# A change to a kernel

A Trainium2 kernel in Tile. Each change is traced through the code before it is run; then its result is given, and at the end why.

## The inputs

From the reference program:

~~~python
D_MODEL = 1024
BATCH = 1
SEQ = 512
DEPTH = 1
D_MIX = 2 * D_MODEL
D_ML = D_MIX // 2
N_ML_HEADS = 4
ML_HEAD_DIM = D_ML // N_ML_HEADS
QK_CONV = 4
ML_CHUNK = 128
D_CV = D_MIX - D_ML
CV_KERNEL = 31
N_IN = 2 * D_ML + D_ML + D_ML + 2 * N_ML_HEADS + 2 * D_CV
D_FF = ((8 * D_MODEL // 3 + 127) // 128) * 128
FFN_KERNEL = 3
N_MOD = 6
EPS = 1e-6
DEPTH_2 = 2
CHUNK = 64
Q_BLOCK = 128
N_MIXERS = 2
FOX_HEADS = 16
FOX_HEAD_DIM = D_MODEL // FOX_HEADS
HGRN_EXPAND = 128
HGRN_HEADS = D_MODEL // HGRN_EXPAND
HGRN_HEAD_DIM = HGRN_EXPAND
D_FF_2 = -(-8 * D_MODEL // (3 * 256)) * 256
N_FOX = (DEPTH_2 + 1) // 2
N_HGRN = DEPTH_2 // 2
_drawn_inputs = setup_inputs
def setup_inputs(seed=0):
    out = dict(first_inputs(seed))
    for name, value in second_inputs(seed + 1).items():
        if name != "x":
            out[name + "_2"] = value
    return out
def setup_inputs(seed=0):
    import zlib
    import numpy as np
    out = dict(_drawn_inputs(seed))
    spreads = {}
    factors = {'qk_conv_b': 8.0,
     'igate_b': 200.0,
     'cv_ln_b': 4.023,
     'ffn_conv_b': 3.252,
     'hgrn_gnorm_2': 133.042}
    for name, (base, spread) in spreads.items():
        noise = np.random.default_rng([zlib.crc32(name.encode()), seed]).standard_normal(out[name].shape)
        drawn = base * np.exp(spread * noise) if base else spread * noise
        out[name] = __import__('jax').numpy.asarray(drawn.astype(out[name].dtype))
    for name, factor in factors.items():
        out[name] = (out[name] * factor).astype(out[name].dtype)
    return out
~~~

## The kernel

This version passes the check below. Parts that the changes do not touch are left out, as marked.

~~~python
from contextlib import contextmanager
import numpy as np
import concourse.bass as bass
import concourse.tile as tile
from concourse import mybir
from concourse.masks import make_identity
F32 = mybir.dt.float32
F32R = mybir.dt.float32r
U8 = mybir.dt.uint8
AF = mybir.ActivationFunctionType
ALU = mybir.AluOpType
PSUM = bass.MemoryType.PSUM
T = 512
HALVES = (slice(0, 256), slice(256, 512))
D = 1024
KB = 8
# ... lines 17 to 22 left out
_PCOLS = [
    ("c", 8), ("ada_b", 48), ("mix_pre_g", 8), ("mix_post_g", 8), ("ffn_pre_g", 8),
# ... lines 25 to 28 left out
PCOL = {}
# ... lines 30 to 38 left out
def units(w, starts):
    kb = w.shape[0] // 128
    u = np.stack([w[:, s:s + 128].reshape(kb, 128, 128).transpose(1, 0, 2) for s in starts])
    return np.ascontiguousarray(u).reshape(len(starts), 128, kb * 128)
def units_tok(w, start):
    u = []
    for g in range(4):
        blk = w[:, start + g * 256:start + (g + 1) * 256].reshape(2, 4, 128, 256)
        u.append(blk.transpose(0, 2, 1, 3).reshape(2, 128, 1024))
# ... lines 48 to 50 left out
def layout(inp):
    g = {k: np.asarray(v) for k, v in inp.items()}
    out = {}
    out["xT"] = np.ascontiguousarray(g["x"][0].reshape(T, KB, 128).transpose(2, 1, 0)).reshape(128, KB * T)
# ... lines 55 to 59 left out
    put("ada_b", cols(g["ada_b"]))
    for n in ("mix_pre_g", "mix_post_g", "ffn_pre_g", "ffn_post_g", "ml_norm_g", "cv_dw_b", "cv_ln_g",
# ... lines 62 to 71 left out
    a = g["ada_w"][0].reshape(KB, 128, 6, 8, 128)
    out["ada0"] = np.ascontiguousarray(a[:, :, 0:2].transpose(3, 1, 0, 2, 4)).reshape(8, 128, 2048)
    out["ada1"] = np.ascontiguousarray(a[:, :, 2:].reshape(KB, 128, 8, 512).transpose(2, 1, 0, 3)).reshape(8, 128, 4096)
    w = g["w_in"][0]
    out["wgate"] = np.ascontiguousarray(w[:, 4096:4104].reshape(KB, 128, 8).transpose(1, 0, 2)).reshape(128, 64)
# ... lines 77 to 84 left out
    def ffn(tag, up, down, first, second):
        out["up" + tag] = units(up, [s for j in range(FFB) for s in (first + 128 * j, second + 128 * j)])
        for i, (c0, n) in enumerate(CHUNKS):
            out["dn%s%d" % (tag, i)] = units(down[c0 * 128:(c0 + n) * 128], seq(0, 8))
    ffn("a", g["ffn_up"][0], g["ffn_down"][0], FFB * 128, 0)
    for i, tag in enumerate("bc"):
        ffn(tag, g["ffn_w_in_2"][i], g["ffn_w_out_2"][i], 0, FFB * 128)
    w = g["fox_w_in_2"][0]
    out["wff"] = np.ascontiguousarray(w[:, 3072:].reshape(KB, 128, FOXH).transpose(1, 0, 2)).reshape(128, 8 * FOXH)
# ... lines 94 to 101 left out
    return out
class Weights:
    def __init__(self, k, names):
        self.k = k
        self.src = [(n, u) for n, order in names for u in order]
        self.raw = []
        self.done = self.taken = 0
        self.ready = []
    def load(self, upto):
        k = self.k
        while len(self.raw) < min(upto, len(self.src)):
            n, u = self.src[len(self.raw)]
            ap = k.A[n]
            t = k.wp.tile([128, 1024], F32, name="w", tag="w", bufs=k.bufs["w"])[:, 0:ap.shape[2]]
            k.nc.sync.dma_start(t, ap[u])
            self.raw.append(t)
    def split(self, upto):
        k, nc = self.k, self.k.nc
        while self.done < min(upto, len(self.src)):
            self.load(self.done + 1)
            raw = self.raw[self.done]
            size = raw.shape[1]
            wh = k.wp.tile([128, 1024], F32R, name="wh", tag="wh", bufs=k.bufs["wh"])[:, 0:size]
            nc.scalar.copy(wh, raw)
            wl = k.wp.tile([128, 1024], F32R, name="wl", tag="wl", bufs=k.bufs["wl"])[:, 0:size]
# ... lines 127 to 132 stand in the diff
            self.load(self.taken + 1 + self.k.load_ahead)
        self.taken += 1
# ... lines 135 to 140 stand in the diff
        self.ss = k.blk("ss")
    def square(self, m, hf):
        k = self.k
        c = slice(0, T) if hf is None else HALVES[hf]
        if m == KB - 1:
            self.last[hf] = k.tmp(shape=[128, 256])
            k.nc.scalar.activation(self.last[hf], self.y[m][:, c], AF.Square)
        else:
            k.square_acc(self.ss[:, c], self.y[m][:, c], m == 0)
    def r(self, hf):
        return self.k.rms(self.ss[:, HALVES[hf]], D, [self.last[hf]])
class Norm:
    def __init__(self, k, g, gn, name=None):
        self.k, self.g, self.gn, self.name = k, g, gn, name
        self.U, self.rb, self.n, self.done = [], {}, [0, 0], set()
        self.ss, self.last, self.box = None, {}, {"r": {}}
    def chain(self, out, hf):
        k = self.k
        yield
        r = out.r(hf)
        yield
        self.out = out
        self.rb[hf] = k.bcast(r)
        while self.n[hf] < KB:
            yield
            self.upto(self.n[hf] + 1, hf)
    def upto(self, n, hf):
        while self.n[hf] < min(n, KB):
            self.block(self.n[hf], hf)
            self.n[hf] += 1
            if self.n[hf] == KB:
                self.k.sides.append(self.pre(hf))
    def block(self, j, hf):
        k, nc, c = self.k, self.k.nc, HALVES[hf]
        x, s = k.X[j][:, c], self.gn[:, j:j + 1]
        k.residual(x, self.out.y[j][:, c], self.rb[hf], self.g[:, j:j + 1])
        if len(self.U) <= j:
            self.U.append((k.blk("U", F32R), k.blk("U", F32R)))
        hi, lo = self.U[j][0][:, c], self.U[j][1][:, c]
        nc.scalar.activation(hi, x, AF.Copy, scale=s)
        k.V.scalar_tensor_tensor(lo, x, s, hi.bitcast(F32), op0=ALU.mult, op1=ALU.subtract)
        if self.ss is None:
            self.ss = k.blk("ss")
        if j == KB - 1:
            self.last[hf] = k.tmp(shape=[128, 256])
            nc.scalar.activation(self.last[hf], x, AF.Square)
        else:
            k.square_acc(self.ss[:, c], x, j == 0)
    def pre(self, hf):
        k, c = self.k, HALVES[hf]
        yield
        r = self.box["r"][hf] = k.rms(self.ss[:, c], D, [self.last[hf]])
        yield
        if "rb" not in self.box:
            self.box["rb"] = k.blk("rb")
        k.nc.scalar.copy(self.box["rb"][:, c], k.bcast(r))
        self.done.add(hf)
    def get(self, kb, hf):
        k = self.k
        while hf not in self.rb:
            k.slot()
        self.upto(kb + 2, hf)
        return self.U[kb]
    def finish(self):
        while len(self.done) < 2:
            self.k.slot()
        if self.name:
            self.k.dump(self.name, self.k.X)
class ModNorm:
    box = None
    def __init__(self, k, g, gain, shift):
        self.k, self.g, self.gain, self.shift = k, g, gain, shift
        self.U, self.rb, self.n, self.ss = [], {}, [0, 0], None
    def chain(self, out, hf):
# ... lines 215 to 218 left out
        rb = k.bcast(r)
        if self.ss is None:
            self.ss = k.blk("ss")
        for j in range(KB):
            x = k.X[j][:, c]
            k.residual(x, out.y[j][:, c], rb, self.g[:, j:j + 1])
            if j == KB - 1:
                last = k.tmp(shape=[128, 256])
                k.nc.scalar.activation(last, x, AF.Square)
            else:
                k.square_acc(self.ss[:, c], x, j == 0)
# ... lines 230 to 232 left out
        r = k.rms(self.ss[:, c], D, [last])
        yield
        rb = k.tmp(shape=[128, 256])
        k.nc.scalar.copy(rb, k.bcast(r))
        self.rb[hf] = rb
    def get(self, kb, hf):
        k, c = self.k, HALVES[hf]
        while hf not in self.rb:
            k.slot()
        while self.n[hf] < min(kb + 2, KB):
            j = self.n[hf]
            t = k.tmp(shape=[128, 256])
            k.V.tensor_mul(t, k.X[j][:, c], self.rb[hf])
            k.V.tensor_scalar(t, t, self.gain[:, j:j + 1], self.shift[:, j:j + 1], op0=ALU.mult, op1=ALU.add)
            if len(self.U) <= j:
                self.U.append((k.blk("U", F32R), k.blk("U", F32R)))
            hi, lo = self.U[j][0][:, c], self.U[j][1][:, c]
            k.nc.scalar.copy(hi, t)
            k.V.tensor_sub(lo, t, hi.bitcast(F32))
            self.n[hf] += 1
        return self.U[kb]
    def finish(self):
        self.k.dump("x1", self.k.X)
class Final:
    def __init__(self, k, g):
        self.k, self.g = k, g
    def chain(self, out, hf):
# ... lines 260 to 263 left out
        rb = k.bcast(r)
        o = k.out.rearrange("p (k t) -> p k t", k=KB)
        for j in range(KB):
            x = k.X[j][:, c]
            k.residual(x, out.y[j][:, c], rb, self.g[:, j:j + 1])
            k.nc.sync.dma_start(o[:, j, c], x)
class Kernel:
    def __init__(self, tc, A, out, dump=None, stop=None):
        self.tc, self.nc, self.A, self.out = tc, tc.nc, A, out
        self.dump_fn, self.stop = dump, stop
        self.V, self.PE = self.nc.vector, self.nc.tensor
        self.load_ahead = 5
        self.posts, self.sides = [], []
        self.waiting = []
        self.maxside, self.rate, self.credit = 2, 1.0, 0.0
    def dump(self, name, tiles):
        if self.dump_fn:
            self.dump_fn(self, name, tiles)
    def blk(self, tag, dt=F32, shape=None):
        return self.bp.tile(shape or [128, T], dt, name=tag, tag=tag, bufs=self.bufs[tag])
    def tmp(self, dt=F32, shape=None):
        return self.blk("t", dt, shape)
    def mm(self, shape=None):
        return self.pp.tile(shape or [128, T], F32, name="mm", tag="mm", bufs=4)
    def ax(self, shape=None):
        return self.pp.tile(shape or [128, T], F32, name="ax", tag="ax", bufs=4)
    def small(self, shape, dt=F32, tag="sm", bufs=6):
        return self.sp.tile(shape, dt, name=tag, tag=tag, bufs=bufs)
    def const(self, shape, name, dt=F32):
        return self.cp.tile(shape, dt, name=name, tag=name)
    def p(self, name, i=0, n=1):
        o, _ = PCOL[name]
        return self.par[:, o + i:o + i + n]
    def post(self, fn, lag=1):
        self.posts.append([lag, fn])
    def slot(self):
        for e in self.posts:
            e[0] -= 1
        while self.posts and self.posts[0][0] < 0:
            self.posts.pop(0)[1]()
        while self.waiting and len(self.sides) < self.maxside:
            self.sides.append(self.waiting.pop(0))
        self.credit += self.rate
        while self.credit >= 1.0:
            self.credit -= 1.0
            for g in list(self.sides):
                if next(g, self) is self:
                    self.sides.remove(g)
            while self.waiting and len(self.sides) < self.maxside:
                self.sides.append(self.waiting.pop(0))
    def fill(self, gen, late=1000000):
        p = self.tc.cur_priority
        self.tc.cur_priority = p + late
        for _ in gen:
            pass
        self.tc.cur_priority = p
    def side(self, gen):
        self.waiting.append(gen)
    def flush_posts(self):
        while self.posts:
            self.posts.pop(0)[1]()
    def drain(self):
        while self.sides or self.waiting:
            self.credit = 0.0
            self.slot()
        self.flush_posts()
    def mm3(self, ps, lhs, rhs, start, stop):
        (lh, ll), (rh, rl) = lhs, rhs
        mm = self.PE.matmul
        mm(ps, lh, rh, start=start, stop=False)
        mm(ps, lh, rl, start=False, stop=False)
        mm(ps, ll, rh, start=False, stop=stop)
    def unit(self, U, evac, lag=1):
        wh, wl = self.W.take()
        ps = self.mm()
        kb = wh.shape[1]
        for k in range(kb):
            self.mm3(ps, (wh[:, k], wl[:, k]), U[k], k == 0, k == kb - 1)
            if k in (2, 5) or k == kb - 1:
                if k == kb - 1:
                    self.post(lambda: evac(ps), lag)
                self.slot()
    def unit_tok(self, U, evac, lag=1):
        ws = [self.W.take(256), self.W.take(256)]
        mm = self.PE.matmul
        for tb in range(4):
            ts = slice(tb * 128, (tb + 1) * 128)
            ps = self.mm([128, 256])
            for k in range(KB):
                wh, wl = ws[k // 4]
                lh, ll = U[k][0][:, ts], U[k][1][:, ts]
                mm(ps, lh, wh[:, k % 4], start=k == 0, stop=False)
                mm(ps, lh, wl[:, k % 4], start=False, stop=False)
                mm(ps, ll, wh[:, k % 4], start=False, stop=k == 7)
                if k in (3, 7):
# ... lines 359 to 371 stand in the diff
                for ps, ev in zip(pss, evacs):
                    self.post(lambda ps=ps, ev=ev: ev(ps), 0)
            self.slot()
    def group_halves(self, norm, evacs, extra=None):
        n = len(evacs)
        ws = [self.W.take(ahead=n if i == 0 else 0, load=i == 0) for i in range(n)]
        pss = [self.mm() for _ in range(n)]
        for hf, c in enumerate(HALVES):
            if hf == 0:
                key = lambda q: (q[0] + 2 * (q[1] == n - 1), q[1])
            else:
                key = lambda q: q if q[0] < 5 else (5 + q[1], q[0])
            seen = -1
            for e, (k, i) in enumerate(sorted(((k, i) for k in range(KB) for i in range(n)), key=key)):
                U = norm.get(k, hf)
                if k > seen:
                    seen = k
                    if extra:
                        extra(k, (U[0][:, c], U[1][:, c]), c)
                self.mm3(pss[i][:, c], (ws[i][0][:, k], ws[i][1][:, k]), (U[0][:, c], U[1][:, c]), k == 0, k == KB - 1)
                if e % n == n - 1:
                    self.slot()
        norm.finish()
        for ps, ev in zip(pss, evacs):
            self.post(lambda ps=ps, ev=ev: ev(ps), 0)
        self.slot()
    def tail(self, F, out, evac, nxt, done=4):
        kb, n = len(F), KB - done
        ws = [self.W.take(ahead=n - 1 if i == 0 else 0, load=i == 0) for i in range(n)]
        pss = [self.mm() for _ in range(n)]
        for hf, c in enumerate(HALVES):
            for i, ((wh, wl), ps) in enumerate(zip(ws, pss)):
                for k in range(kb):
                    self.mm3(ps[:, c], (wh[:, k], wl[:, k]), (F[k][0][:, c], F[k][1][:, c]), k == 0, k == kb - 1)
                    if k == kb - 1:
                        self.post(lambda ps=ps, i=i, hf=hf: evac(done + i, ps, hf), 0 if i == n - 1 else 1)
                    if k in (kb // 2 - 1, kb - 1):
                        self.slot()
            self.sides.append(nxt.chain(out, hf))
    def col_sums(self, ps, ss, more=()):
        src, n = [ss, *more], ps.shape[1]
        for i, a in enumerate(src):
            for tb in range(n):
                self.PE.matmul(ps[:, tb], a[:, tb * 128:(tb + 1) * 128], self.ones[:, 0:ps.shape[2]],
                               start=i == 0 and tb == 0, stop=i == len(src) - 1 and tb == n - 1)
    def rpow(self, v):
        r = self.small([128, v.shape[1]], tag="r")
        self.nc.gpsimd.tensor_tensor(r, v, self.neghalf[:, 0:v.shape[1]], op=ALU.pow)
        return r
    def bcast(self, r):
        n = r.shape[1]
        ps = self.ax([128, n * 128])
        for tb in range(n):
            self.PE.transpose(ps[:, tb * 128:(tb + 1) * 128], r[:, tb:tb + 1].to_broadcast([128, 128]), self.ident)
        return ps
    def rms(self, ss, n, more=()):
        tbs = ss.shape[1] // 128
        ps = self.ax([128, tbs, 128])
        self.col_sums(ps, ss, more)
        v = self.small([128, tbs], tag="v")
        self.V.tensor_scalar(v, ps[:, :, 0], 1.0 / n, EPS, op0=ALU.mult, op1=ALU.add)
        return self.rpow(v)
    def square_acc(self, ss, src, first):
        nc = self.nc
        if first:
            nc.scalar.activation(ss, src, AF.Square)
        else:
            sq = self.tmp(shape=list(src.shape))
            nc.scalar.activation(sq, src, AF.Square)
            self.V.tensor_add(ss, ss, sq)
    def hilo(self, src, tag, tag2=None):
        nc = self.nc
        hi, lo = self.blk(tag, F32R), self.blk(tag2 or tag, F32R)
        nc.scalar.copy(hi, src)
        self.V.tensor_sub(lo, src, hi.bitcast(F32))
        return hi, lo
    def setup(self):
# ... lines 449 to 455 left out
        self.ones = self.const([128, 128], "ones")
        self.V.memset(self.ones, 1.0)
        self.neghalf = self.const([128, 16], "neghalf")
        self.V.memset(self.neghalf, -0.5)
    def load_x(self):
        X = []
        src = self.A["xT"].rearrange("p (k t) -> p k t", k=KB)
        for k in range(KB):
            t = self.blk("X")
            self.nc.sync.dma_start(t, src[:, k])
            X.append(t)
        return X
    def rows_hilo(self, src, tag):
        n = src.shape[0]
        hi, lo = self.blk(tag, F32R, [n, T]), self.blk(tag, F32R, [n, T])
        self.nc.scalar.copy(hi, src)
        self.V.tensor_sub(lo, src, hi.bitcast(F32))
        return hi, lo
    def row_bcast(self, rows, h):
        hi, lo = rows
        n = hi.shape[0]
        ps = self.ax()
        sel = self.identr[0:n, h:h + 1].to_broadcast([n, 128])
        self.PE.matmul(ps, sel, hi, start=True, stop=False)
        self.PE.matmul(ps, sel, lo, start=False, stop=True)
        return ps
    def ada_load(self, j):
        raw = [self.blk("H") for _ in range(4)]
# ... lines 484 to 503 stand in the diff
            t = self.blk(tag)
            self.nc.sync.dma_start(t, self.A["ada1"][i][:, k * 512:(k + 1) * 512])
            raws.append(t)
        acc = self.blk(tag2)
        def work():
            for k in range(KB):
                src = raws[k]
                if k == 0:
                    self.V.tensor_scalar(acc, src, self.cs[:, 0:1], None, op0=ALU.mult)
                else:
                    self.V.scalar_tensor_tensor(acc, src, self.cs[:, k:k + 1], acc, op0=ALU.mult, op1=ALU.add)
                yield
        def fin():
            ps = self.ax([128, 4, 128])
            self.col_sums(ps, acc)
# ... lines 519 to 532 stand in the diff
        nc.scalar.activation(th, half_c, AF.Tanh)
        self.cs = self.const([128, 8], "cs")
        self.V.scalar_tensor_tensor(self.cs, th, 1.0, half_c, op0=ALU.add, op1=ALU.mult)
# ... lines 536 to 572 stand in the diff
        def ev_gt(j):
            def f(ps):
                th_[j] = self.tmp()
                nc.scalar.activation(th_[j], ps, AF.Tanh, scale=0.5)
            return f
        def conv(j):
            y = self.blk("Y")
            nc.scalar.activation(y, G[j], AF.Identity, scale=cvw[:, 240 + j:241 + j], bias=self.p("cv_dw_b", j))
            yield
            for s in range(1, CVK):
                w = (30 - s) * 8 + j
                self.V.scalar_tensor_tensor(y[:, s:], G[j][:, :T - s], cvw[:, w:w + 1], y[:, s:],
                                            op0=ALU.mult, op1=ALU.add)
                yield
            Y.append(y)
            if j == 1:
                ysum.append(self.blk("ss"))
                self.V.tensor_add(ysum[0], Y[0], Y[1])
            elif j > 1:
                self.V.tensor_add(ysum[0], ysum[0], y)
        ysum = []
        mod = self.const([128, 32], "mod")
        fins = []
        def ev_a(j):
            def f(ps):
                g = self.blk("G")
                self.V.scalar_tensor_tensor(g, th_.pop(j), 1.0, ps, op0=ALU.add, op1=ALU.mult)
# ... lines 600 to 608 stand in the diff
                fins.append(self.ada_part(mod, j // 2 - 2, "H", "H"))
        V = [[self.blk("X") for _ in range(2)] for _ in range(4)]
        H = [None] * 8
        qk, tho = {}, {}
        def ev_qk(h, i):
            def f(ps):
                blk = (i // 2) * 8 + h * 2 + i % 2
                w = lambda j: self.p("qk_conv_w", j * 16 + blk)
                t = self.tmp()
                nc.scalar.activation(t, ps, AF.Identity, scale=w(3), bias=self.p("qk_conv_b", blk))
                for s in range(1, 4):
                    self.V.scalar_tensor_tensor(t[:, s:], ps[:, :T - s], w(3 - s), t[:, s:], op0=ALU.mult, op1=ALU.add)
                q = self.blk("Q")
                nc.scalar.activation(q, t, AF.Silu)
                qk[h, i] = q
            return f
        def ev_o(i):
            def f(ps):
                tho[i] = self.blk("Q")
                nc.scalar.activation(tho[i], ps, AF.Tanh, scale=0.5)
            return f
        def ev_v(h):
            def f(tb, ps):
                nc.scalar.copy(V[tb][h // 2][:, (h % 2) * 256:(h % 2) * 256 + 256], ps)
            return f
        for h in range(NH):
            for i in range(4):
                self.unit(U, ev_qk(h, i))
                if h == 1 and i % 2 == 1:
                    fins.pop(0)()
            self.unit_tok(U, ev_v(h))
            self.side(self.ml_head(h, qk, V, tho, H))
# ... lines 641 to 643 left out
        X = self.X = self.load_x()
        def ev_h(n):
            def f(ps):
                mix.y[n] = self.blk("Q")
                nc.scalar.copy(mix.y[n], ps)
            return f
        def getH(k):
            while H[k] is None:
                self.slot()
            return H[k]
        yhl = []
        self.side(self.y_chain(Y, ysum[0], yhl))
        fins.append(self.ada_part(mod, 2, "U", "U"))
        self.group(4, getH, [ev_h(n) for n in range(4)])
        Hs = [getH(k) for k in range(KB)]
        for n in range(4, 8):
            self.unit(Hs, ev_h(n))
            if n == 4:
                fins.append(self.ada_part(mod, 3, "U", "U"))
        g1, sh2, sc2, g2 = [mod[:, i * 8:(i + 1) * 8] for i in range(4)]
# ... lines 664 to 671 left out
        def getY(k):
            while len(yhl) <= k:
                self.slot()
            return yhl[k]
        fins.pop(0)()
        fins.append(self.ada_part(mod, 4, "U", "U"))
        self.group(4, getY, [lambda ps, n=n: ev_y(n, ps, None) for n in range(4)])
        fins.pop(0)()
        fins.append(self.ada_part(mod, 5, "U", "U"))
        def modulation():
# ... lines 682 to 688 left out
            self.V.scalar_tensor_tensor(gp2, sc2, 1.0, self.p("ffn_pre_g", 0, 8), op0=ALU.add, op1=ALU.mult)
        self.sides.append(modulation())
        self.tail(yhl, mix, ev_y, nxt)
        def ada_g2(j):
            if j in (2, 4):
                fins.append(self.ada_part(mod, 5 + j // 2, "G", "Q"))
            if j in (10, 12):
                fins.pop(0)()
# ... lines 697 to 703 left out
    def gate_chain(self, ps):
        nc = self.nc
        g8 = self.blk("Q", shape=[8, T])
        self.V.tensor_scalar(g8, ps, self.p("gate_b")[0:8], None, op0=ALU.add)
        F = self.blk("Q", shape=[8, T])
# ... lines 709 to 715 left out
        psA = self.ax([4, T])
        self.PE.matmul(psA, selI, g8, start=True, stop=False)
        self.PE.matmul(psA, selF, F, start=False, stop=True)
        psF = self.ax([4, T])
        self.PE.matmul(psF, self.ident[0:8, 4:8], F, start=True, stop=True)
        yield
        Ar = self.blk("Q", shape=[4, T])
        self.V.tensor_copy(Ar, psA)
        M = self.blk("Q", shape=[4, T])
        self.V.tensor_tensor_scan(M, Ar, Ar, 0.0, op0=ALU.max, op1=ALU.max)
        mt = self.blk("Q", shape=[4, T])
# ... lines 727 to 729 left out
        self.negM = self.rows_hilo(negM, "rb")
        yield
        yield
        pc = self.ax([128, 2, 4, 4])
        for tb in range(4):
            ts = slice(tb * 128, (tb + 1) * 128)
            self.PE.matmul(pc[:, 0, tb], Ar[:, ts], self.ident[0:4, 0:4], start=True, stop=True)
            self.PE.matmul(pc[:, 1, tb], mt[:, ts], self.ident[0:4, 0:4], start=True, stop=True)
# ... lines 738 to 741 left out
        nc.scalar.activation(self.em2, pc[:, 1], AF.Exp, scale=-2.0)
        self.dump("gates", [Ar, mt])
    def ml_head(self, h, qk, V, tho, H):
# ... lines 745 to 787 left out
        for e in range(2):
# ... lines 789 to 794 left out
            if e:
                yield
                sq = self.tmp()
# ... lines 798 to 809 left out
        self.V.tensor_scalar(d2, d2, EPS, None, op0=ALU.mult)
# ... lines 811 to 814 left out
        rb = self.bcast(r)
# ... lines 816 to 831 left out
    def y_chain(self, Y, ys, out):
        nc = self.nc
        for _ in range(2):
            yield
        mu = self.ax()
        self.PE.matmul(mu, self.ones, ys, start=True, stop=True)
        vs = self.blk("ss")
        for j in range(8):
# ... lines 840 to 843 left out
            else:
                sq = self.tmp()
# ... lines 846 to 849 left out
        rb = self.blk("rb")
# ... lines 851 to 863 left out
        nc.scalar.activation(a, a, AF.Exp, scale=-1.0)
        nc.scalar.activation(a, a, AF.Ln, bias=1.0)
        yield
        b = self.tmp(shape=[n, T])
        self.V.scalar_tensor_tensor(b, x, 0.0, a, op0=ALU.min, op1=ALU.subtract)
# ... lines 869 to 876 left out
        self.V.scalar_tensor_tensor(x, t, g, x, op0=ALU.mult, op1=ALU.add)
    def ffn(self, norm, nxt, beside=lambda j: None):
# ... lines 879 to 881 left out
        acc = out.y
# ... lines 883 to 890 left out
                    self.V.tensor_mul(t, ps, box["rb"])
                nc.scalar.activation(s, t, AF.Silu)
                if box is not None:
                    self.V.tensor_mul(s, s, box["rb"])
# ... lines 895 to 902 left out
        def ev_d(ci, m, ps, hf=None):
# ... lines 904 to 911 left out
        for ci, (c0, n) in enumerate(CHUNKS):
            F = []
# ... lines 914 to 925 left out
            ev = lambda m: lambda ps, ci=ci: ev_d(ci, m, ps)
# ... lines 927 to 936 left out
        nc.scalar.activation(t, ps, AF.Identity, scale=w(2), bias=self.p("ffn_conv_b", b))
# ... lines 938 to 942 left out
    def proj_out(self, O, nxt):
        out = Out(self)
        def ev(m, ps, hf=None):
            c = slice(0, T) if hf is None else HALVES[hf]
            if out.y[m] is None:
                out.y[m] = self.blk("Y")
            self.nc.scalar.copy(out.y[m][:, c], ps[:, c])
            out.square(m, hf)
        def get(k):
            while O[k] is None:
                self.slot()
            return O[k]
        self.group(4, get, [lambda ps, m=m: ev(m, ps) for m in range(4)])
        self.drain()
        self.tail(O, out, ev, nxt)
    def fox(self, norm, nxt):
        nc = self.nc
        U, box = norm.U, norm.box
        wfh, wfl = self.wf
        V = [[self.blk("G") for _ in range(2)] for _ in range(4)]
        qs, ks, O = {}, {}, [None] * 8
        fl = self.ax([FOXH, T])
        def extra(k, u, c):
            self.mm3(fl[:, c], (wfh[:, k], wfl[:, k]), u, k == 0, k == 7)
# ... lines 967 to 969 left out
                self.V.scalar_tensor_tensor(q, ps, -0.125, box["rb"], op0=ALU.mult, op1=ALU.mult)
# ... lines 971 to 975 left out
                self.V.tensor_mul(k, ps, box["rb"])
                ks[p] = k
            return f
        def ev_v(g):
            def f(tb, ps):
                nc.scalar.activation(V[tb][g // 2][:, (g % 2) * 256:(g % 2) * 256 + 256], ps, AF.Copy,
                                     scale=box["r"][tb // 2][:, tb % 2:tb % 2 + 1])
            return f
        self.group_halves(norm, [ev_q(0), ev_k(0), ev_q(1), ev_k(1)], extra=extra)
# ... lines 985 to 996 left out
        self.V.tensor_mul(fl, ps, box["rb"][0:FOXH])
# ... lines 998 to 1003 left out
    def fox_pair(self, p, qs, ks, V, O):
        nc = self.nc
        mm = self.PE.matmul
# ... lines 1007 to 1144 left out
    def hgrn(self, norm, nxt):
        nc = self.nc
        U, box = norm.U, norm.box
        Fs, qs, gs, O = {}, {}, {}, [None] * 8
        V = [[None] * 2 for _ in range(4)]
        def ev_f(h):
            def f(ps):
                t = self.tmp()
                self.V.tensor_mul(t, ps, box["rb"])
                nc.scalar.activation(t, t, AF.Sigmoid)
                f = self.blk("G")
                self.V.tensor_scalar(f, t, self.oml[:, h:h + 1], self.lb[:, h:h + 1], op0=ALU.mult, op1=ALU.add)
                Fs[h] = f
            return f
        def ev_q(h):
            def f(ps):
                q = self.blk("Q")
                self.V.tensor_mul(q, ps, box["rb"])
                qs[h] = q
            return f
        def ev_g(h):
            def f(ps):
                g = self.blk("Q")
                self.V.tensor_mul(g, ps, box["rb"])
# ... lines 1169 to 1171 left out
        def ev_v(g):
            def f(tb, ps):
                if V[tb][g // 2] is None:
                    V[tb][g // 2] = self.blk("Y")
                nc.scalar.activation(V[tb][g // 2][:, (g % 2) * 256:(g % 2) * 256 + 256], ps, AF.Copy,
                                     scale=box["r"][tb // 2][:, tb % 2:tb % 2 + 1])
            return f
        self.group_halves(norm, [ev_f(h) for h in range(4)])
# ... lines 1180 to 1189 left out
    def hgrn_head(self, h, Fs, qs, gs, V, O):
# ... lines 1191 to 1193 left out
        kk, bl = Fs[h], self.blk("Q")
        nc.scalar.activation(bl, kk, AF.Ln)
        self.V.tensor_scalar(kk, kk, -1.0, 1.0, op0=ALU.mult, op1=ALU.add)
        yield
        for tb in range(4):
            ts = slice(tb * 128, (tb + 1) * 128)
            self.V.tensor_tensor_scan(bl[:, ts], self.ones, bl[:, ts], 0.0, op0=ALU.mult, op1=ALU.add)
# ... lines 1201 to 1203 left out
        mm = self.PE.matmul
        pd = self.ax()
        for i in range(4):
            ts = slice(i * 128, (i + 1) * 128)
            mm(pd[:, ts], kk[:, ts], q[:, ts], start=True, stop=True)
        Pd = self.tmp()
        i4 = lambda a: a.rearrange("p (i n) -> p i n", n=128)
        def factors(B):
            v = lambda a: a.rearrange("p (n two b) -> p n two b", two=2, b=B)
            nn = T // (2 * B)
            bm = v(bl)[:, :, 0, B - 1:B].to_broadcast([128, nn, B])
            W = self.tmp()
            self.V.tensor_sub(v(W)[:, :, 0], bm, v(bl)[:, :, 0])
            self.V.tensor_sub(v(W)[:, :, 1], v(bl)[:, :, 1], bm)
            nc.scalar.activation(W, W, AF.Exp)
            return W
        def mult(B, W):
            v = lambda a: a.rearrange("p (n two b) -> p n two b", two=2, b=B)
            self.V.tensor_mul(v(W)[:, :, 0], v(W)[:, :, 0], v(kk)[:, :, 0])
            self.V.tensor_mul(v(W)[:, :, 1], v(W)[:, :, 1], v(q)[:, :, 1])
        def prod(W):
            ps = self.ax()
            for i in range(4):
                ts = slice(i * 128, (i + 1) * 128)
                mm(ps[:, ts], W[:, ts], W[:, ts], start=True, stop=True)
            return ps
        def put(li, B, ps):
            half = lambda a: a.rearrange("p (i n two b) -> p i n two b", i=4, two=2, b=B)[:, :, :, 1]
            self.V.copy_predicated(half(Pd), self.lmask[:, li].rearrange("p (n b) -> p n b", b=B)[:, None]
                                           .to_broadcast([128, 4, 64 // B, B]), half(ps))
        Bs = (64, 32, 16, 8, 4, 2, 1)
        W = factors(Bs[0])
        yield
        self.V.tensor_tensor(i4(Pd), i4(pd), self.ident[:, None, :].to_broadcast([128, 4, 128]), op=ALU.mult)
        ps = None
        for li, B in enumerate(Bs):
            mult(B, W)
# ... lines 1241 to 1244 left out
            ps = prod(W)
            W = Wn
# ... lines 1247 to 1250 left out
        for i in range(3):
            nc.scalar.activation(tile_(EL, i), tile_(bl, i), AF.Exp, scale=-1.0, bias=tot(i))
        nc.scalar.activation(ER[:, 0:384], bl[:, 128:], AF.Exp)
        et = self.small([128, 2], tag="et")
# ... lines 1255 to 1263 left out
        po1 = self.ax([128, 2, 128])
        mm(po1[:, 0], tile_(EL, 0), tile_(ER, 0), start=True, stop=True)
        mm(po1[:, 1], tile_(EL, 2), tile_(ER, 2), start=True, stop=True)
        po2 = self.ax([128, 2, 256])
        for i, l in enumerate((3, 1)):
            for j, r in enumerate((1, 3)):
                mm(po2[:, i, j * 128:(j + 1) * 128], tile_(EL, l), tile_(ER, r), start=True, stop=True)
# ... lines 1271 to 1275 left out
        yield
        while V[3][h // 4] is None or h not in gs:
            yield
        po = self.ax()
        vs = lambda s: V[s][h // 4][:, (h % 4) * 128:(h % 4 + 1) * 128]
        for i in range(4):
            mm(tile_(po, i), vs(i), tile_(Pd, i), start=i == 0, stop=False)
        mm(tile_(po, 1), vs(0), P1[:, 0], start=False, stop=False)
        mm(tile_(po, 3), vs(2), P1[:, 1], start=False, stop=False)
        mm(po[:, 256:], vs(0), P2[:, 0], start=False, stop=False)
        mm(po[:, 256:], vs(1), P2[:, 1], start=False, stop=True)
        yield
        sq = self.tmp()
        nc.scalar.activation(sq, po, AF.Square)
        yield
        r = self.rms(sq, 128)
        yield
        rbo = self.bcast(r)
        yield
        rbs = self.tmp()
        nc.scalar.copy(rbs, rbo)
        o = self.tmp()
        self.V.scalar_tensor_tensor(o, po, self.p("gnorm"), rbs, op0=ALU.mult, op1=ALU.mult)
        self.V.tensor_mul(o, o, gs[h])
        self.dump("hgo%d" % h, [o])
# ... lines 1301 to 1307 stand in the diff
        for h in range(NH):
            names += some("wqk", 4 * h, 4 * h + 4) + some("wv", 2 * h, 2 * h + 2) + some("wo", 2 * h, 2 * h + 2)
        names += every("woh") + every("woy")
        def ffn(tag):
            out = []
            for i, (c0, n) in enumerate(CHUNKS):
                out += some("up" + tag, 2 * c0, 2 * (c0 + n)) + every("dn%s%d" % (tag, i))
            return out
        names += ffn("a") + some("wfqk", 0, 4)
        for p in range(8):
            if p % 2 == 0:
                names += some("wfv", p, p + 2)
            if p >= 2:
                names += some("wfqk", 2 * p, 2 * p + 2)
        names += every("wfo") + ffn("b") + every("whf")
        for h in range(8):
            names += some("whqg", 2 * h, 2 * h + 2)
            if h % 2 == 0:
                names += some("whv", h, h + 2)
        names += every("who") + ffn("c")
        with tc.tile_pool(name="cp", bufs=1) as self.cp, tc.tile_pool(name="sp", bufs=8) as self.sp, \
                tc.tile_pool(name="bp", bufs=1) as self.bp, tc.tile_pool(name="wp", bufs=1) as self.wp, \
                tc.tile_pool(name="pp", bufs=1, space=PSUM) as self.pp, tc.manual_schedule(engines={mybir.EngineType.PE, mybir.EngineType.SP}):
            self.W = Weights(self, names)
            self.setup()
            norm, beside = self.first()
            nxt = Norm(self, self.gm2, self.gains(0, 0), "x2")
            self.ffn(norm, nxt, beside)
            if self.stop == 1:
                return
            norm, nxt = nxt, Norm(self, self.gains(0, 1), self.gains(0, 2), "xmid0")
            self.fox(norm, nxt)
            if self.stop == 2:
                return
            norm, nxt = nxt, Norm(self, self.gains(0, 3), self.gains(1, 0), "xend0")
            self.ffn(norm, nxt)
            if self.stop == 3:
                return
            norm, nxt = nxt, Norm(self, self.gains(1, 1), self.gains(1, 2), "xmid1")
            self.hgrn(norm, nxt)
            if self.stop == 4:
                return
            norm, nxt = nxt, Final(self, self.gains(1, 3))
            self.ffn(norm, nxt)
            self.drain()
def kernel(**inputs):
# ... lines 1354 to 1357 left out
    A = {n: nc.dram_tensor("in_" + n, a.shape, F32, kind="ExternalInput").ap() for n, a in arrays.items()}
    out = nc.dram_tensor("out_0_dram", (128, KB * T), F32, kind="ExternalOutput").ap()
    with tile.TileContext(nc) as tc:
        Kernel(tc, A, out).run()
    r = run_bass_kernel_spmd(nc, [{"in_" + n: a for n, a in arrays.items()}], core_ids=[0])
    y = np.asarray(r.results[0]["out_0_dram"]).reshape(128, KB, T)
    return np.ascontiguousarray(y.transpose(2, 1, 0)).reshape(1, T, D)
~~~

## The check

Each version is built for the chip and then run in the instruction-level simulator with its race detector on. The run must end, and the outputs must be finite and agree with the reference within bounds. A version can fail by a data race, a semaphore race, a deadlock, NaN or inf, wrong values, a read of memory that it has not written, or a refusal by the build. The simulator fills memory that was never written with NaN and refuses most reads of bytes that still belong to an earlier tile. Tile gives a tile its slot at its first write; tiles of one tag take their slots in the order in which the code first writes them, while other ready work may be reordered; a deadlock over slots is found when the kernel is built.

## Change 1, to the kernel above

~~~diff
--- before.py
+++ after.py
@@ -127,6 +127,17 @@
             k.V.tensor_sub(wl, raw, wh.bitcast(F32))
             self.ready.append((wh, wl))
             self.done += 1
+    def take_blocks(self, tag):
+        k = self.k
+        self.load(self.done + 1)
+        raw = self.raw[self.done]
+        parts = []
+        for i in range(2):
+            src = raw[:, i * 512:(i + 1) * 512]
+            parts.append(k.hilo(src, tag))
+        self.done += 1
+        self.taken += 1
+        return Blocks([p[0] for p in parts]), Blocks([p[1] for p in parts])
     def take(self, n=128, ahead=2, load=True):
         self.split(self.taken + 1 + ahead)
         if load:
@@ -135,6 +146,11 @@
         v = lambda t: t.rearrange("p (k n) -> p k n", n=n)
         wh, wl = self.ready.pop(0)
         return v(wh), v(wl)
+class Blocks:
+    def __init__(self, tiles):
+        self.tiles = tiles
+    def __getitem__(self, at):
+        return self.tiles[at[1] // 4][:, at[1] % 4 * 128:at[1] % 4 * 128 + 128]
 class Out:
     def __init__(self, k):
         self.k, self.y, self.last = k, [None] * KB, {}
@@ -359,13 +375,11 @@
                     if k == 7:
                         self.post(lambda tb=tb, ps=ps: evac(tb, ps), lag)
                     self.slot()
-    def group(self, n, get, evacs, kb=KB, extra=None, ahead=1):
+    def group(self, n, get, evacs, kb=KB, ahead=1):
         ws = [self.W.take(ahead=n - 1 + ahead if i == 0 else 0, load=i == 0) for i in range(n)]
         pss = [self.mm() for _ in range(n)]
         for k in range(kb):
             U = get(k)
-            if extra:
-                extra(k, U)
             for (wh, wl), ps in zip(ws, pss):
                 self.mm3(ps, (wh[:, k], wl[:, k]), U, k == 0, k == kb - 1)
             if k == kb - 1:
@@ -484,20 +498,19 @@
         for i in range(4):
             self.nc.sync.dma_start(raw[i], self.A["ada0"][j][:, i * 512:(i + 1) * 512])
         return raw
-    def ada_first(self, j, raw):
-        acc = self.tmp(shape=[128, 256])
-        for k in range(KB):
+    def ada_cols(self, ps, raw):
+        for i in range(2):
+            for k in range(KB):
+                o = k % 2 * 256 + i * 128
+                self.PE.matmul(ps[:, i], raw[k // 2][:, o:o + 128], self.cs[:, k:k + 1].to_broadcast([128, 128]),
+                               start=k == 0, stop=k == KB - 1)
+    def ada_acc(self, acc, raw, ks):
+        for k in ks:
             src = raw[k // 2][:, k % 2 * 256:(k % 2 + 1) * 256]
             if k == 0:
                 self.V.tensor_scalar(acc, src, self.cs[:, 0:1], None, op0=ALU.mult)
             else:
                 self.V.scalar_tensor_tensor(acc, src, self.cs[:, k:k + 1], acc, op0=ALU.mult, op1=ALU.add)
-        ps = self.ax([128, 2, 128])
-        for i in range(2):
-            self.PE.matmul(ps[:, i], acc[:, i * 128:(i + 1) * 128], self.ones, start=True, stop=True)
-        m = self.small([128, 2], tag="m0")
-        self.V.tensor_tensor(m, ps[:, :, 0], self.p("ada_b", 0, 16).rearrange("p (i j) -> p i j", j=8)[:, :, j], op=ALU.add)
-        return m
     def ada_part(self, m, i, tag, tag2):
         raws = []
         for k in range(KB):
@@ -519,14 +532,16 @@
             self.V.tensor_add(m[:, i * 4:(i + 1) * 4], ps[:, :, 0], self.p("ada_b", 16 + i * 4, 4))
         self.fill(work(), 500000)
         return fin
-    def first(self):
-        nc = self.nc
-        wg = self.tmp(shape=[128, 64])
+    def start(self):
+        nc = self.nc
+        wg = self.blk("wg", shape=[128, 64])
         nc.sync.dma_start(wg, self.A["wgate"])
         X = self.load_x()
         raws = [self.ada_load(0)]
-        self.W.load(4)
-        raws += [self.ada_load(1), self.ada_load(2)]
+        self.W.load(1)
+        raws.append(self.ada_load(1))
+        self.W.load(3)
+        raws.append(self.ada_load(2))
         half_c = self.const([128, 8], "half_c")
         self.V.tensor_scalar(half_c, self.p("c", 0, 8), 0.5, None, op0=ALU.mult)
         th = self.const([128, 8], "thc")
@@ -536,37 +551,91 @@
         for name in ("cv_dw_w", "ml_norm_g"):
             w = self.p(name, 0, PCOL[name][1])
             self.V.tensor_scalar(w, w, 0.5, None, op0=ALU.mult)
-        wgh, wgl = self.tmp(F32R, [128, 8, 8]), self.tmp(F32R, [128, 8, 8])
+        wgh, wgl = self.blk("wgs", F32R, [128, 8, 8]), self.blk("wgs", F32R, [128, 8, 8])
         wgv = wg.rearrange("p (k n) -> p k n", n=8)
         nc.scalar.copy(wgh, wgv)
         self.V.tensor_sub(wgl, wgv, wgh.bitcast(F32))
-        ss = self.tmp()
-        for k in range(KB):
+        by_pe = (0,)
+        accs, ms, U = {}, {}, []
+        def acc(j, part):
+            if j < KB and j not in by_pe:
+                if j not in accs:
+                    accs[j] = self.tmp(shape=[128, 256])
+                self.ada_acc(accs[j], raws[j], range(part * 4, part * 4 + 4))
+        def mod(j):
+            ps = self.ax([128, 2, 128])
+            if j in by_pe:
+                self.ada_cols(ps, raws[j])
+            else:
+                for i in range(2):
+                    self.PE.matmul(ps[:, i], accs[j][:, i * 128:(i + 1) * 128], self.ones, start=True, stop=True)
+            m, gp = self.small([128, 2], tag="m0"), self.small([128, 1], tag="gp")
+            self.V.tensor_tensor(m, ps[:, :, 0], self.p("ada_b", 0, 16).rearrange("p (i j) -> p i j", j=8)[:, :, j],
+                                 op=ALU.add)
+            self.V.scalar_tensor_tensor(gp, m[:, 1:2], 1.0, self.p("mix_pre_g", j), op0=ALU.add, op1=ALU.mult)
+            t, hi = self.tmp(), self.blk("U", F32R)
+            nc.scalar.activation(hi, X[j], AF.Identity, scale=gp, bias=m[:, 0:1])
+            nc.scalar.activation(t, X[j], AF.Identity, scale=gp, bias=m[:, 0:1])
+            ms[j] = t, hi
+        def low(j):
+            t, hi = ms.pop(j)
+            lo = self.blk("U", F32R)
+            self.V.tensor_sub(lo, t, hi.bitcast(F32))
+            U.append((hi, lo))
+        def norm(j):
+            if j < KB:
+                self.V.tensor_mul(X[j], X[j], rb)
+        ss, sq = self.blk("ss"), self.tmp()
+        for k in range(KB - 1):
             self.square_acc(ss, X[k], k == 0)
-        r = self.rms(ss, D)
+        nc.scalar.activation(sq, X[KB - 1], AF.Square)
+        r = self.rms(ss, D, [sq])
+        acc(0, 0)
+        acc(0, 1)
         rb = self.tmp()
         nc.scalar.copy(rb, self.bcast(r))
-        U = []
-        def prep(k):
-            m = self.ada_first(k, raws[k])
-            if k + 3 < KB:
-                raws.append(self.ada_load(k + 3))
-            gp = self.small([128, 1], tag="gp")
-            self.V.scalar_tensor_tensor(gp, m[:, 1:2], 1.0, self.p("mix_pre_g", k), op0=ALU.add, op1=ALU.mult)
-            self.V.scalar_tensor_tensor(X[k], X[k], gp, rb, op0=ALU.mult, op1=ALU.mult)
-            h, l = self.blk("U", F32R), self.blk("U", F32R)
-            nc.scalar.activation(h, X[k], AF.Identity, bias=m[:, 0:1])
-            self.V.scalar_tensor_tensor(l, X[k], m[:, 0:1], h.bitcast(F32), op0=ALU.add, op1=ALU.subtract)
-            U.append((h, l))
-        def get(k):
-            if k == 0:
-                prep(0)
-            if k + 1 < KB:
-                prep(k + 1)
-            return U[k]
+        norm(0)
+        mod(0)
+        norm(1)
+        ws = [self.W.take(ahead=0, load=False)]
+        acc(1, 0)
+        low(0)
+        acc(1, 1)
         gates = self.ax([8, T])
-        def extra(k, u):
-            self.mm3(gates, (wgh[:, k], wgl[:, k]), u, k == 0, k == 7)
+        pss = [self.mm() for _ in range(4)] + [self.ax() for _ in range(2)]
+        lag = (0, 0, 0, 1, 2, 3)
+        for s in range(KB + 3):
+            todo = [(i, s - d) for i, d in enumerate(lag) if 0 <= s - d < KB]
+            if s < 5:
+                if s == 0:
+                    ws += [self.W.take(ahead=0, load=False) for _ in range(2)]
+                elif s == 1:
+                    ws.append(self.W.take(ahead=0))
+                elif s < 4:
+                    ws.append(self.W.take_blocks("Y"))
+            if s + 3 < KB:
+                raws.append(self.ada_load(s + 3))
+                if s < 3:
+                    self.W.load(s + 4)
+            def run(part):
+                for i, k in part:
+                    wh, wl = ws[i]
+                    self.mm3(pss[i], (wh[:, k], wl[:, k]), U[k], k == 0, k == KB - 1)
+            if s < KB:
+                self.mm3(gates, (wgh[:, s], wgl[:, s]), U[s], s == 0, s == KB - 1)
+            run(todo[:2])
+            if s + 1 < KB:
+                mod(s + 1)
+                norm(s + 2)
+                acc(s + 2, 0)
+                low(s + 1)
+                acc(s + 2, 1)
+            run(todo[2:])
+        return U, gates, pss
+    def first(self):
+        nc = self.nc
+        with self.tc.manual_schedule(engines={mybir.EngineType.DVE, mybir.EngineType.Activation}):
+            U, gates, pss = self.start()
         G, Y = [], []
         cvw = self.p("cv_dw_w", 0, 248)
         th_ = {}
@@ -600,9 +669,11 @@
                 G.append(g)
                 self.fill(conv(j))
             return f
-        self.group(4, get, [ev_gt(0), ev_a(0), ev_gt(1), ev_a(1)], extra=extra, ahead=0)
+        for ps, ev in zip(pss, [ev_gt(0), ev_a(0), ev_gt(1), ev_a(1), ev_gt(2), ev_a(2)]):
+            self.post(lambda ps=ps, ev=ev: ev(ps), 0)
+        self.slot()
         self.side(self.gate_chain(gates))
-        for j in range(2, 8):
+        for j in range(3, 8):
             self.unit(U, ev_gt(j))
             self.unit(U, ev_a(j))
             if j in (4, 6):
@@ -1301,7 +1372,7 @@
         O[h] = self.hilo(o, "H")
     def run(self):
         tc, nc = self.tc, self.nc
-        self.bufs = {"w": 3, "wh": 4, "wl": 4, "X": 8, "U": 16, "Y": 8, "G": 8, "Q": 8, "H": 16, "t": 8, "rb": 2, "ss": 3}
+        self.bufs = {"w": 3, "wh": 4, "wl": 4, "X": 8, "U": 16, "Y": 8, "G": 8, "Q": 8, "H": 16, "t": 8, "rb": 2, "ss": 3, "wg": 1, "wgs": 2}
         every = lambda n: [(n, range(self.A[n].shape[0]))]
         some = lambda n, a, b: [(n, range(a, b))]
         names = every("wglu")
~~~

### Trace

1. The diff, hunk by hunk.
   - `take_blocks`: splits one raw `w` tile into four [128, 512] tiles of a given tag; advances `done` and `taken`.
   - `Blocks`: maps `[:, k]` to tile `k // 4`, columns `k % 4 * 128`.
   - `group`: loses `extra`.
   - `ada_first` becomes `ada_cols` (PE) and `ada_acc` (DVE).
   - `start`: new tags `wg` and `wgs`; load order 1, ada 1, 3, ada 2; a 3-stage skewed loop over six units, four in `mm` and two in `ax`, traced under `manual_schedule` for DVE and Activation.
   - `first`: posts six evacuations; the unit loop starts at j = 3.
   - `run`: `bufs` gains `wg` 1 and `wgs` 2, that is 256 + 512 bytes of payload.

2. `Blocks` indices. `wh[:, k]` arrives as `(slice, k)`, so `at[1]` is k. k = 0 gives tile 0 columns 0:128, k = 3 gives 384:512, k = 7 gives tile 1 columns 384:512. The raw unit is 1024 wide, so the parts are 0:512 and 512:1024. `hilo(src, "Y")` writes hi and lo of 512 columns, and two units make 2 × 2 × 2 = 8 `Y` tiles against 8 bufs. The `conv` tiles of tag `Y` come later and wait for the last matmuls of units 4 and 5, which nothing later blocks. Indices are right.

3. `ada_cols` accumulation. Does the second `start` in one bank spoil the first group? The outer loop is i, so all eight k of `ps[:, 0]` finish before `ps[:, 1]` starts. The Trainium skill's PSUM page says `first_mm` clears bits and not data, so the finished columns stay. Closed by `for i in range(2): for k in range(KB)`. Operand `raw[k // 2][:, o:o + 128]` has o = k % 2 * 256 + i * 128, at most 384, in bounds of 512.

4. PSUM slots. `ax` has 4. First writes in order: rms, bcast, mod 0, gates, mod 1 (s = 0), mod 2 (s = 1), mod 3 then `pss[4]` (s = 2), mod 4 then `pss[5]` (s = 3). From then on gates, `pss[4]` and `pss[5]` hold three and the mods rotate on the fourth; each mod is freed by the `tensor_tensor` into `m`. Gates and pss evacuate after the loop. `mm` has 4 for `pss[0..3]`. Four plus four single-bank slots cover eight banks, and this alone gives no cycle.

5. Data order in the norm part. `norm(0)` precedes `mod(0)`, and `norm(1)` precedes `mod(1)` at s = 0; `norm(s + 2)` at s precedes `mod(s + 2)` at s + 1. `low(s + 1)` appends `U[s + 1]` before stage s + 1 reads it. `acc(1, ·)` runs before the loop and `acc(s + 2, ·)` in it, each a stage before the `mod` that reads it. Every U entry is written before it is read.

6. `ws` length. s = 0: one before the loop plus two, three entries for i = 0..2. s = 1 adds i = 3, whose lag is 1; s = 2 adds i = 4; s = 3 adds i = 5. Each arrives in the stage that first uses it.

7. Now the raw weights: tag `w` has 3 slots. `load(1)`, `load(3)`: raw 0, 1, 2 in slots 0, 1, 2. `take(ahead=0, load=False)` before the loop: `split(1)`, `done` = 1, `taken` = 1. At s = 0 two more takes: `done` = 3, `taken` = 3. Then `ada_load(3)` and `W.load(4)`: raw 3 into slot 0, which raw 0's split has released.

8. s = 1: `ws.append(self.W.take(ahead=0))`, with `load` left True. `split(3 + 1 + 0)` splits raw 3, `done` = 4. Then `self.load(self.taken + 1 + self.k.load_ahead)` with `self.load_ahead = 5` and `taken` still 3: `load(9)`. This issues raw 4, 5, 6, 7, 8, five unsplit tiles in three slots. Raw 4, 5, 6 get slots 1, 2, 0, all released. Raw 7 needs raw 4's release and raw 8 needs raw 5's.

9. Does the ordinary use have the same excess? With the default `ahead=2`, `done` reaches `taken + 3` and the load reaches `taken + 6`: three outstanding, equal to `"w": 3`. With `ahead=0` the split stops at `taken + 1`, so five are outstanding. The excess belongs to this call alone among those in `start`.

10. An excess only makes SP wait; does something that frees raw 5 stand behind that wait? After the take in s = 1 the code runs `raws.append(self.ada_load(s + 3))`, that is `ada_load(4)`. Its four DMAs are on `nc.sync` and follow raw 8 in code order. SP is under `manual_schedule(engines={PE, SP})` in `run`, so they stay behind it. The later `W.load(5)` and `W.load(6)` issue nothing, as nine are already listed.

11. The releases. Raw 4: `take_blocks` at s = 2, ahead of that stage's `acc`; its reads are `nc.scalar.copy` and the DVE `tensor_sub` in `hilo`. It needs only raw 4's arrival, so raw 7 proceeds. Raw 5: `take_blocks` at s = 3, again with a DVE `tensor_sub`.

12. Between them, s = 2 runs `acc(s + 2, 0)`, that is `acc(4, 0)`: j = 4 is not in `by_pe = (0,)`, so the DVE reads `raws[4][0]`, written by `ada_load(4)`. DVE is manually ordered in `start`, so this stands before the s = 3 `tensor_sub` of raw 5.

13. The cycle: DVE `acc(4, 0)` waits for the `ada_load(4)` DMA. That DMA stands on SP behind the raw 8 DMA. Raw 8 waits for slot 2, held by raw 5. Raw 5 is released only after the DVE `tensor_sub` at s = 3, which stands behind `acc(4, 0)`. All four edges close. Could the H slots break it? `ada_load(4)` takes the slots of `raws[0]`, freed by `mod(0)`; that is not the obstacle. Could the omitted `setup` lines change `load_ahead`? They are not shown; the printed value is 5.

14. Remaining places. Posts: six entries with lag 0 are all run in the one `slot()`, in the order gt 0, a 0, gt 1, a 1, gt 2, a 2, so `th_.pop(j)` finds its tile. `wg` and `wgs` have entries in `bufs`. Nothing else fails.

15. Weighing: no ordering race or wrong index was found, and the slot cycle holds on every schedule that keeps SP and DVE in code order. The forecast is a deadlock, found as the slots are assigned in the build. The remaining doubt is how the nested `manual_schedule` combines with the outer one.

Verdict before the run: it deadlocks (chance of passing: 8 in 100).

### Result

The version deadlocked.

~~~text
DeadlockException: Deadlock detected!
Tile wh_750 (needed by I-751, InstTensorCopy from kernel.py::125) is waiting for a slot of tag 'wh' (without tag= or offset=, a tile's tag is its name) of pool 'wp' (bufs=4); all of that tag's slots are held by wh_216, wh_238, wh_242, wh_291.
Tile w_303 (needed by I-304, InstDMACopy from kernel.py::116) is waiting for a slot of tag 'w' (without tag= or offset=, a tile's tag is its name) of pool 'wp' (bufs=3); all of that tag's slots are held by w_297, w_299, w_301.
If the tiles on a line above must be live at the same time, raise bufs= for their tag or give some of them another tag.
  line 1431, in kernel: with tile.TileContext(nc) as tc:
~~~

## Trying a fix

Step 13's cycle, with step 8's excess. Counting names from `wh_291` (raw 3's split) makes `w_297`, `w_299`, `w_301` raw 5, 6, 7 and `w_303` raw 8. `wh_750`, raw 6's split, waits on units 0 to 3, stalled by the same cycle. The stage 1 take must list nothing early.

~~~diff
--- before.py
+++ after.py
@@ -611,5 +611,5 @@
                     ws += [self.W.take(ahead=0, load=False) for _ in range(2)]
                 elif s == 1:
-                    ws.append(self.W.take(ahead=0))
+                    ws.append(self.W.take(ahead=0, load=False))
                 elif s < 4:
                     ws.append(self.W.take_blocks("Y"))
~~~

Stage 1 now issues `ada_load(4)` and then raw 4 through `W.load(5)`; stage 2 issues `ada_load(5)` and raw 5. Their slots are those of raw 1 and raw 2, already split, so SP waits on nothing behind it. Raw 6 is first listed by the ordinary take after the loop, where three raw tiles are outstanding. The remaining risk is a later slot cycle or a shortage of space that the deadlock hid; neither shows in the printed lines. Chance of passing: 87 in 100.

The patched version passed the check.

The run confirms that `load=False` on the stage 1 take removes the deadlock and that no hidden fault fails this check; the patched version was not run on a chip. The patch cures the fault for the check. It gives up the early listing of raw 5 to 8: raw 5 is now listed at stage 2 and raw 6 after the loop. That the stage 1 take "must list nothing early" is stricter than the cycle requires: raw 4, 5 and 6 would have taken released slots even ahead of `ada_load(4)`, and it is raw 8, waiting for raw 5, that closes the cycle. All other parts of the change stay, and the printed code shows no other place to mend.

## Why change 1 failed

The deciding rule is that a tile gets its slot at its first write, while SP and DVE keep code order. It comes from the statement of the check and from the two `manual_schedule` calls.

In the earlier kernel the same `self.load` line was safe. `group` with `ahead=0` and n = 4 split four units before `load(6)`, so two were outstanding against the three slots of `"w": 3`.

On a chip. The build stops while the instructions are being ordered, so no program exists and nothing reaches a chip.

The trace in hindsight. The forecast was right, by the real cause: steps 8 to 13 decided it.

Step 1 is false in "a 3-stage skewed loop": `range(KB + 3)` runs 11 trips, with lags from 0 to 3.

Settled: step 15's doubt about the nested `manual_schedule`, since the build met the deadlock, and step 13's about `load_ahead`, since the names of the message fit `load(9)`. The patched version keeps the PSUM, `Y`, `U` and post orders that steps 2 to 6 and 14 closed, and it passed.

To carry over. When a prefetching take is called with a smaller split-ahead, count loaded minus split units against the tag's `bufs`. If the excess waits on an in-order DMA queue, check whether a later load there feeds the in-order compute engine that must free the slot.
